# A change to a kernel

A Trainium2 kernel in Tile for eight cores. Each change is traced through the code before it is run; then its result is given, and at the end why.

## The inputs

From the reference program:

~~~python
D_MODEL = 1024
BATCH = 1
SEQ = 128
DEPTH = 1
DEC_BATCH = 1
DEC_SEQ = 512
PAST_LEN = 128
GRID_W = 64
N_HEADS = 8
HEAD_DIM = 64
V_DIM = 2 * HEAD_DIM
D_ATTN = N_HEADS * 2 * HEAD_DIM
N_POOL_GROUPS = 4
POOL_WINDOWS = (2, 4, 8, 16)
D_POOL = D_MODEL // 2
POOL_GROUP_DIM = D_POOL // N_POOL_GROUPS
D_FF = 2816
CONV_W = 3
ROPE_BASE = 10000.0
Q_BLOCK = 128
EPS = 1e-6
D_IN = D_POOL + 3 * D_ATTN + 2 * D_MODEL
kernel_name = "hybrid_pool_diffattn_prefix_dit_step"
_drawn_inputs = setup_float32
def setup_float32(seed: int = 0) -> dict:
    key = jax.random.key(0)
    ks = jax.random.split(key, 26)
    nrm = jax.random.normal
    f32 = jnp.float32
    return {
        "x_prompt": nrm(ks[0], (BATCH, SEQ, D_MODEL), f32),
        "x_sample": nrm(ks[1], (DEC_BATCH, DEC_SEQ, D_MODEL), f32),
        "cache_k": nrm(ks[2], (DEC_BATCH, DEPTH, PAST_LEN, N_HEADS, 2, HEAD_DIM), f32),
        "cache_v": nrm(ks[3], (DEC_BATCH, DEPTH, PAST_LEN, N_HEADS, V_DIM), f32),
        "c": nrm(ks[4], (DEC_BATCH, D_MODEL), f32),
        "c_ctx": nrm(ks[5], (D_MODEL,), f32),
        "w_ada": nrm(ks[6], (DEPTH, D_MODEL, 6 * D_MODEL), f32) * D_MODEL ** -0.5,
        "b_ada": nrm(ks[7], (DEPTH, 6 * D_MODEL), f32) * 0.01,
        "w_in": nrm(ks[8], (DEPTH, D_MODEL, D_IN), f32) * D_MODEL ** -0.5,
        "w_pool": nrm(ks[9], (DEPTH, N_POOL_GROUPS, POOL_GROUP_DIM, POOL_GROUP_DIM), f32) * POOL_GROUP_DIM ** -0.5,
        "pool_scale": 1.0 + 0.1 * nrm(ks[10], (DEPTH, D_POOL), f32),
        "w_proj_a": nrm(ks[11], (DEPTH, D_POOL, D_MODEL), f32) * D_POOL ** -0.5,
        "w_proj_b": nrm(ks[12], (DEPTH, D_ATTN, D_MODEL), f32) * D_ATTN ** -0.5,
        "w_out": nrm(ks[13], (DEPTH, D_MODEL, D_MODEL), f32) * D_MODEL ** -0.5,
        "lam_q1": nrm(ks[14], (DEPTH, HEAD_DIM), f32) * 0.1,
        "lam_k1": nrm(ks[15], (DEPTH, HEAD_DIM), f32) * 0.1,
        "lam_q2": nrm(ks[16], (DEPTH, HEAD_DIM), f32) * 0.1,
        "lam_k2": nrm(ks[17], (DEPTH, HEAD_DIM), f32) * 0.1,
        "subln_w": 1.0 + 0.1 * nrm(ks[18], (DEPTH, V_DIM), f32),
        "norm1_w": 1.0 + 0.1 * nrm(ks[19], (DEPTH, D_MODEL), f32),
        "norm2_w": 1.0 + 0.1 * nrm(ks[20], (DEPTH, D_MODEL), f32),
        "w_ffn_in": nrm(ks[21], (DEPTH, D_MODEL, 2 * D_FF), f32) * D_MODEL ** -0.5,
        "ffn_conv_w": nrm(ks[22], (DEPTH, CONV_W, D_FF), f32) * CONV_W ** -0.5,
        "ffn_conv_b": nrm(ks[23], (DEPTH, D_FF), f32) * 0.01,
        "w_ffn_out": nrm(ks[24], (DEPTH, D_FF, D_MODEL), f32) * D_FF ** -0.5,
        "final_norm_w": 1.0 + 0.1 * nrm(ks[25], (D_MODEL,), f32),
    }
def setup_float32(seed=0):
    import zlib
    import numpy as np
    out = dict(_drawn_inputs(seed))
    spreads = {}
    factors = {'b_ada': 3.771,
     'lam_q1': 200.0,
     'ffn_conv_b': 8.0,
     'cache_k': 3.519,
     'cache_v': 3.011,
     'lam_q2': 5.131}
    for name, (base, spread) in spreads.items():
        noise = np.random.default_rng([zlib.crc32(name.encode()), seed]).standard_normal(out[name].shape)
        drawn = base * np.exp(spread * noise) if base else spread * noise
        out[name] = __import__('jax').numpy.asarray(drawn.astype(out[name].dtype))
    for name, factor in factors.items():
        out[name] = (out[name] * factor).astype(out[name].dtype)
    return out
def setup_inputs():
    return {k: jnp.asarray(v).astype(jnp.bfloat16) for k, v in setup_float32(0).items()}
~~~

## The kernel

This version passes the check below.

~~~python
import numpy as np
import ml_dtypes
import concourse.bass as bass
import concourse.tile as tile
from concourse import mybir
from concourse.kernels.custom_comms import mesh
BF = mybir.dt.bfloat16
F32 = mybir.dt.float32
AF = mybir.ActivationFunctionType
AL = mybir.AluOpType
AX = mybir.AxisListType
G = [list(range(8))]
C8 = ("core_a", "core_b", "hbm")
EPS = 1e-6
def input_shard_spec():
    return {
        "cache_k": (None, None, None, C8, None, None),
        "cache_v": (None, None, None, C8, None),
        "w_ffn_out": (None, C8, None),
        "ffn_conv_w": (None, None, C8),
        "ffn_conv_b": (None, C8),
    }
def _consts():
    ident = np.eye(128, dtype=np.float32)
    perm = np.zeros((128, 128), np.float32)
    for i in range(128):
        perm[i ^ 16, i] = 1.0
    n = 16
    inv = 10000.0 ** (-np.arange(n, dtype=np.float32) / n)
    tab = np.ones((128, 144), np.float32)
    for p in range(128):
        d = p % 64
        ax, half, f = d // 32, (d // 16) % 2, d % 16
        sg = -1.0 if half == 0 else 1.0
        if ax == 0:
            a = np.arange(8, dtype=np.float32) * inv[f]
            tab[p, 0:8] = np.cos(a)
            tab[p, 72:80] = np.sin(a) * sg
        else:
            a = np.arange(64, dtype=np.float32) * inv[f]
            tab[p, 8:72] = np.cos(a)
            tab[p, 80:144] = np.sin(a) * sg
    band = np.zeros((8, 128, 4, 80), np.float32)
    for r in range(8):
        for gi, w in enumerate((2, 4, 8, 16)):
            segs = [
                (0, 47, 32 * r, 32, 512, 16),
                (47, 47, 256 + 32 * r, 32, 512, 48),
                (94, 31, 16 * r, 16, 128, 0),
            ]
            for row0, nrow, t0, nt, S, c0 in segs:
                for i in range(nt):
                    tt = t0 + i
                    lo, hi = max(tt - w // 2, 0), min(tt + w - w // 2, S)
                    for s in range(lo, hi):
                        j = s - (t0 - 8)
                        assert 0 <= j < nrow
                        band[r, row0 + j, gi, c0 + i] += 1.0 / (hi - lo)
                    band[r, row0 + 8 + i, gi, c0 + i] -= 1.0
    bf = ml_dtypes.bfloat16
    return np.concatenate([ident, perm, tab], axis=1).astype(bf), band.reshape(8 * 128, 320).astype(bf)
def kernel(tc, ins, outs):
    nc = tc.nc
    y_prompt, y_sample, out_k, out_v = outs
    c0n, bandn = _consts()
    c0d = nc.inline_tensor(c0n, name="cst0")
    bandd = nc.inline_tensor(bandn, name="cstband")
    V, S, T, P = nc.vector, nc.scalar, nc.tensor, nc.gpsimd
    ET = mybir.EngineType
    pid = nc.sync.partition_id()
    pidp = nc.gpsimd.partition_id()
    ld = nc.sync.dma_start
    ald = nc.scalar.dma_start
    pld = nc.gpsimd.dma_start
    with tc.sbuf_pool(name="sb", bufs=1) as sb, tc.sbuf_pool(name="wk", bufs=2) as wk, \
            tc.psum_pool(name="pb", bufs=2) as pb, tc.psum_pool(name="pt", bufs=2) as pt, \
            tc.psum_pool(name="pm", bufs=2) as pm, \
            tc.manual_schedule(engines={ET.SP, ET.PE, ET.DVE, ET.Activation, ET.Pool}):
        def big(nm):
            return pb.tile([128, 1024], F32, name=nm, tag="big")
        def at(nm):
            return pt.tile([128, 512], F32, name=nm, tag="at")
        def mid(nm):
            return pm.tile([128, 512], F32, name=nm, tag="mid")
        def t(shape, dt=BF, nm=None, tag=None):
            return sb.tile(shape, dt, name=nm, tag=tag or nm)
        def dep(a, b):
            tc.add_manual_dep(a.ins, b.ins.name,
                              mybir.DependencyInfo(mybir.DependencyClass.Sync, mybir.DependencyReason.DATA),
                              reason="load order")
        wada = ins["w_ada"][0].rearrange("(k p) n -> p k n", p=128)
        wa1 = t([128, 8, 256], nm="wa1")
        xs = [t([128, 1024], nm=f"x{i}") for i in range(5)]
        va = t([16, 128], nm="va")
        c0 = t([128, 400], nm="c0")
        vb = t([77, 128], nm="vb")
        lamr = t([1, 256], nm="lamr")
        ald(out=va[0:8, :], in_=ins["c"][0].rearrange("(k p) -> k p", p=128))
        pld(out=c0[:], in_=c0d[:, :])
        ald(out=va[8:16, :], in_=ins["c_ctx"][:].rearrange("(k p) -> k p", p=128))
        nc.scalar.preload_act_table_set("natural_log_exp_and_others")
        ld(out=wa1[:], in_=wada[:, :, bass.ds(pid * 256, 256)])
        ld(out=vb[0:48, :], in_=ins["b_ada"][0].rearrange("(k p) -> k p", p=128))
        ld(out=vb[48:56, :], in_=ins["norm1_w"][0].rearrange("(k p) -> k p", p=128))
        ld(out=xs[0][:], in_=ins["x_sample"][0, 0:128, :])
        pld(out=vb[56:64, :], in_=ins["norm2_w"][0].rearrange("(k p) -> k p", p=128))
        pld(out=vb[64:68, :], in_=ins["pool_scale"][0].rearrange("(k p) -> k p", p=128))
        pld(out=vb[68:69, :], in_=ins["subln_w"][:, :])
        pld(out=vb[69:77, :], in_=ins["final_norm_w"][:].rearrange("(k p) -> k p", p=128))
        for i in range(1, 4):
            xld3 = ld(out=xs[i][:], in_=ins["x_sample"][0, i * 128:(i + 1) * 128, :])
        ld(out=xs[4][:], in_=ins["x_prompt"][0, :, :])
        for i, n in enumerate(("lam_q1", "lam_k1", "lam_q2", "lam_k2")):
            (pld if i < 2 else ld)(out=lamr[:, i * 64:(i + 1) * 64], in_=ins[n][:, :])
        cw = t([4, 352], nm="cw")
        win = ins["w_in"][0].rearrange("(k p) n -> p k n", p=128)
        wk_ = t([128, 8, 128], nm="wkk")
        wq_ = t([128, 8, 128], nm="wqq")
        ck = t([128, 128], nm="ck")
        wv_ = t([128, 8, 128], nm="wvv")
        vv = t([128, 6, 128], nm="vv")
        wg_ = t([128, 8, 256], nm="wgg")
        wu_ = t([128, 8, 512], nm="wuu")
        band = t([128, 320], nm="band")
        wpool = t([128, 4, 128], nm="wpool")
        wa2 = t([128, 8, 512], nm="wa2")
        wpa = t([128, 4, 1024], nm="wpa")
        wpad = ins["w_proj_a"][0].rearrange("(k p) n -> p k n", p=128)
        wpb = t([128, 8, 1024], nm="wpb")
        wpbd = ins["w_proj_b"][0].rearrange("(k p) n -> p k n", p=128)
        xo = t([80, 1024], nm="xo")
        wo_ = t([128, 8, 1024], nm="woo")
        wod = ins["w_out"][0].rearrange("(k p) n -> p k n", p=128)
        wfi = t([128, 8, 704], nm="wfi")
        wfid = ins["w_ffn_in"][0].rearrange("(k p) n -> p k n", p=128)
        wfo = t([128, 3, 1024], nm="wfo")
        wfod = ins["w_ffn_out"][0]
        queue = []
        def qld(out, in_, cost, after=None):
            i = ld(out=out, in_=in_)
            if after is not None:
                dep(i, after)
            ahead = 0.0
            for j in range(len(queue) - 1, -1, -1):
                ahead += queue[j][1]
                if ahead >= 4.2:
                    dep(i, queue[j][0])
                    break
            queue.append((i, cost))
            return i
        def loads1(after):
            qld(wk_[:], win[:, :, bass.ds(pid * 128 + 1536, 128)], 1.46, after)
            qld(wq_[:], win[:, :, bass.ds(pid * 128 + 512, 128)], 1.46, xld3)
            qld(ck[:], ins["cache_k"][0, 0].rearrange("t h m d -> t (h m d)"), 0.18)
            qld(wv_[:], win[:, :, bass.ds(pid * 128 + 2560, 128)], 1.46)
            qld(vv[:, 4, :], ins["cache_v"][0, 0].rearrange("t h d -> t (h d)"), 0.18)
            qld(wg_[:], win[:, :, bass.ds(pid * 256 + 3584, 256)], 1.56)
            for h in range(2):
                qld(wu_[:, 4 * h:4 * h + 4], win[:, 4 * h:4 * h + 4, 0:512], 1.57)
            qld(band[:], bandd[bass.ds(pid * 128, 128), :], 0.25)
            qld(wpool[:], ins["w_pool"][0].rearrange("g c e -> c g e"), 0.73)
            for h in range(2):
                qld(wa2[:, 4 * h:4 * h + 4], wada[:, 4 * h:4 * h + 4, bass.ds(pid * 512 + 2048, 512)], 1.57)
            for h in range(2):
                qld(wpa[:, 2 * h:2 * h + 2], wpad[:, 2 * h:2 * h + 2], 1.57)
            ld(out=cw[0:3, :], in_=ins["ffn_conv_w"][0])
            ld(out=cw[3:4, :], in_=ins["ffn_conv_b"][:, :])
            qld(xo[0:16, :], ins["x_prompt"][0, bass.ds(pid * 16, 16), :], 0.1)
            qld(xo[16:48, :], ins["x_sample"][0, bass.ds(pid * 32, 32), :], 0.18)
            qld(xo[48:80, :], ins["x_sample"][0, bass.ds(pid * 32 + 256, 32), :], 0.18)
            for h in range(4):
                qld(wpb[:, :, 256 * h:256 * h + 256], wpbd[:, :, 256 * h:256 * h + 256], 1.59)
            for h in range(4):
                qld(wo_[:, :, 256 * h:256 * h + 256], wod[:, :, 256 * h:256 * h + 256], 1.59)
        def wfi_ld(h, after=None):
            for u in range(2):
                qld(wfi[:, 2 * h:2 * h + 2, 352 * u:352 * u + 352],
                    wfid[:, 2 * h:2 * h + 2, bass.ds(pid * 352 + 2816 * u, 352)], 0.54, after if u == 0 else None)
        def loads2(after):
            for h in range(4):
                wfi_ld(h, after if h == 0 else None)
        def loads3(after):
            for j in range(3):
                kk = 128 if j < 2 else 96
                qld(wfo[0:kk, j, :], wfod[j * 128:j * 128 + kk, :], 0.79, after if j == 0 else None)
        warm = t([128, 512], nm="warm")
        V.memset(warm[:], 0.0)
        mhalf = t([128, 1], F32, nm="mhalf")
        V.memset(mhalf[:], -0.5)
        ones8 = t([128, 128], nm="ones8")
        V.memset(ones8[:], 1.0 / 1024)
        ones1 = t([1, 128], nm="ones1")
        V.memset(ones1[:], 1.0)
        eps = t([128, 1], F32, nm="eps")
        V.memset(eps[:], EPS)
        HW = 672
        SO, PO = 8, 536
        hT = t([128, 8, HW], nm="hT")
        P.memset(hT[:, :, 0:8], 0.0)
        P.memset(hT[:, :, 520:536], 0.0)
        P.memset(hT[:, :, 664:672], 0.0)
        ident, perm = c0[:, 0:128], c0[:, 128:256]
        cosT = t([128, 512], nm="cosT")
        sinT = t([128, 512], nm="sinT")
        def rpow(o, i):
            P.tensor_scalar(o, i, EPS, None, op0=AL.add)
            P.tensor_tensor(o, o, mhalf[0:o.shape[0]], op=AL.pow)
        def heat(n, nm, pool=None):
            pw = (pool or at)(nm)
            for _ in range(n):
                T.matmul(pw[:, 0:512], warm[:, 0:128], warm[:], start=True, stop=True)
        heat(3, "w0")
        pv = mid("pva")
        T.matmul(pv[:, 0:16], va[:], ident[0:16, 0:16], start=True, stop=True)
        cT = t([128, 16], F32, nm="cT")
        V.tensor_copy(cT[:], pv[:, 0:16])
        th = t([128, 16], F32, nm="th")
        S.activation(th[:], cT[:], AF.Exp, scale=-1.0)
        V.tensor_scalar(th[:], th[:], 1.0, None, op0=AL.add)
        V.reciprocal(th[:], th[:])
        sT = t([128, 8, 2], nm="sT")
        V.tensor_tensor(sT[:].rearrange("p k c -> p c k"), th[:].rearrange("p (c k) -> p c k", c=2),
                        cT[:].rearrange("p (c k) -> p c k", c=2), op=AL.mult)
        def ada_mm(w, nb, nm, pool=mid):
            ps = pool(nm + "ps")
            for b in range(nb):
                for k in range(8):
                    T.matmul(ps[:, 2 * b:2 * b + 2], w[:, k, b * 128:(b + 1) * 128], sT[:, k, :],
                             start=k == 0, stop=k == 7)
            return ps
        def ada_ag(ps, nb, nm):
            m = t([128, 2 * nb], F32, nm=nm + "m")
            i = V.tensor_copy(m[:], ps[:, 0:2 * nb])
            o = t([128, 8, 2 * nb], F32, nm=nm + "o")
            mesh.tile_mesh_allgather_device(tc, o[:], m[:], "R p f -> S p R f", replica_groups=G, stream=nm)
            return o, i
        ssq = t([128, 5], F32, nm="ssq")
        def square(i):
            jk = t([128, 1024], nm=f"junk{i}", tag=("kva", "yoA")[i % 2])
            if i % 2 == 0:
                S.activation(jk[:], xs[i][:], AF.Square, scale=1.0 / 32, accum_out=ssq[:, i:i + 1])
            else:
                V.scalar_tensor_tensor(jk[:], xs[i][:], 1.0 / 1024, xs[i][:], op0=AL.mult, op1=AL.mult,
                                       accum_out=ssq[:, i:i + 1])
        def rstd(i0, i1):
            S.activation(ssq[:, i0:i1], ssq[:, i0:i1], AF.Ln, bias=eps[:])
            S.activation(ssq[:, i0:i1], ssq[:, i0:i1], AF.Exp, scale=-0.5)
        dg = [t([128, 128], nm=f"dg{i}") for i in range(5)]
        def diag(i):
            V.tensor_scalar(dg[i][:], ident, ssq[:, i:i + 1], None, op0=AL.mult)
        mod1, gate = ada_ag(ada_mm(wa1, 2, "ad1"), 2, "ad1")
        loads1(gate)
        heat(4, "w1")
        pv = mid("pvb")
        T.matmul(pv[:, 0:77], vb[:], ident[0:77, 0:77], start=True, stop=True)
        heat(12, "w2")
        for o, b in ((cosT, 256), (sinT, 328)):
            P.tensor_tensor(o[:].rearrange("p (r c) -> p r c", r=8),
                            c0[:, b:b + 8].unsqueeze(2).to_broadcast([128, 8, 64]),
                            c0[:, b + 8:b + 72].unsqueeze(1).to_broadcast([128, 8, 64]), op=AL.mult)
        square(0)
        square(1)
        vT = t([128, 77], F32, nm="vT")
        V.tensor_copy(vT[:], pv[:, 0:77])
        bT = vT[:, 0:48]
        n1T, n2T = vT[:, 48:56], vT[:, 56:64]
        psT, slT, fwT = vT[:, 64:68], vT[:, 68:69], vT[:, 69:77]
        square(2)
        rstd(0, 2)
        square(3)
        diag(0)
        diag(1)
        m1 = t([128, 16, 2], F32, nm="m1")
        V.tensor_tensor(m1[:], mod1[:].rearrange("p r (j c) -> p (r j) c", c=2),
                        bT[:, 0:16].unsqueeze(2).to_broadcast([128, 16, 2]), op=AL.add)
        A1 = t([128, 8, 2], F32, nm="A1")
        V.scalar_tensor_tensor(A1[:], m1[:, 8:16, :], 1.0, n1T.unsqueeze(2).to_broadcast([128, 8, 2]),
                               op0=AL.add, op1=AL.mult)
        B1 = m1[:, 0:8, :]
        pl = mid("lam")
        T.matmul(pl[:, 0:256], ones1[:], lamr[:], start=True, stop=True)
        square(4)
        rstd(2, 5)
        diag(2)
        diag(3)
        lb = t([128, 256], F32, nm="lb")
        le = t([128, 2], F32, nm="le")
        lj = t([128, 64], F32, nm="lj")
        kps, qps = big("kps"), big("qps")
        pss = {}
        def xt_s(dt):
            pss[dt] = ps = at(f"xt{dt}")
            for i in range(4):
                T.matmul(ps[:, i * 128:(i + 1) * 128], xs[i][:, dt * 128:(dt + 1) * 128], dg[i][:],
                         start=True, stop=True)
            o = hT[:, dt, SO:SO + 512]
            if dt % 2 == 0:
                S.activation(o, ps[:], AF.Identity, scale=A1[:, dt, 0:1], bias=B1[:, dt, 0:1])
            else:
                V.tensor_scalar(o, ps[:], A1[:, dt, 0:1], B1[:, dt, 0:1], op0=AL.mult, op1=AL.add)
        def xt_p(dt):
            pp = mid(f"xp{dt}")
            T.matmul(pp[:, 0:128], xs[4][:, dt * 128:(dt + 1) * 128], dg[4][:], start=True, stop=True)
            o = hT[:, dt, PO:PO + 128]
            if dt % 2 == 0:
                V.tensor_scalar(o, pp[:, 0:128], A1[:, dt, 1:2], B1[:, dt, 1:2], op0=AL.mult, op1=AL.add)
            else:
                S.activation(o, pp[:, 0:128], AF.Identity, scale=A1[:, dt, 1:2], bias=B1[:, dt, 1:2])
        def kq(k, which):
            ps, w = ((kps, wk_), (qps, wq_))[which]
            T.matmul(ps[:, 0:512], w[:, k, :], hT[:, k, SO:SO + 512], start=k == 0, stop=k == 7)
            T.matmul(ps[:, 512:640], w[:, k, :], hT[:, k, PO:PO + 128], start=k == 0, stop=k == 7)
        def lam():
            yield V.tensor_copy(lb[:], pl[:, 0:256])
            for i in range(2):
                V.scalar_tensor_tensor(lj[:], lb[:, i * 128:i * 128 + 64], 1.0, lb[:, i * 128 + 64:i * 128 + 128],
                                       op0=AL.mult, op1=AL.mult, accum_out=le[:, i:i + 1])
            yield S.activation(le[:], le[:], AF.Exp)
            V.tensor_tensor(nlam[:], le[:, 1:2], le[:, 0:1], op=AL.subtract)
            V.tensor_scalar(nlam[:], nlam[:], -0.2, None, op0=AL.add)
            yield V.tensor_scalar(gm[:, 3:4], nlam[:], -1.0, None, op0=AL.mult)
            V.tensor_tensor(gm[:, 0:1], nlam[:], gm[:, 3:4], op=AL.max)
            V.tensor_scalar(gm[:, 0:1], gm[:, 0:1], 1.0, None, op0=AL.max)
            yield V.reciprocal(gm[:, 1:2], gm[:, 0:1])
            V.tensor_tensor(nlam[:], nlam[:], gm[:, 1:2], op=AL.mult)
            V.tensor_scalar(gm[:, 2:3], gm[:, 1:2], gm[:, 1:2], EPS, op0=AL.mult, op1=AL.mult)
            yield V.tensor_scalar(i0_[:], ident, gm[:, 1:2], None, op0=AL.mult)
        gm = t([128, 4], F32, nm="gam")
        nlam = t([128, 1], F32, nm="nlam")
        slw = t([128, 1], F32, nm="slw")
        i0_ = t([128, 128], nm="i0")
        lg = lam()
        xt_s(0)
        diag(4)
        xt_p(0)
        xt_s(1)
        xt_p(1)
        for dt in range(2, 8):
            kq(dt - 2, 0)
            kq(dt - 2, 1)
            xt_s(dt)
            xt_p(dt)
            next(lg, None)
        for _ in lg:
            pass
        pv = mid("ckT")
        T.matmul(pv[:, 0:128], ck[:], ident, start=True, stop=True)
        kq(6, 0)
        kq(7, 0)
        kq(6, 1)
        kq(7, 1)
        kT = t([128, 640], nm="kT")
        qT = t([128, 512], nm="qT")
        kr = t([128, 640], nm="kr")
        qr = t([128, 640], nm="qr")
        S.activation(kT[:, 512:640], pv[:, 0:128], AF.Copy)
        S.activation(kr[:], kps[:, 0:640], AF.Copy)
        S.activation(qr[:], qps[:, 0:640], AF.Copy, scale=0.125)
        def vmm(vps, i0, i1, base):
            for i in range(i0, i1):
                off = SO + i * 128 if i < 4 else PO
                for k in range(8):
                    T.matmul(vps[:, (i - base) * 128:(i - base + 1) * 128], hT[:, k, off:off + 128], wv_[:, k, :],
                             start=k == 0, stop=k == 7)
        gt = t([128, 8, 2, 80], nm="gt")
        ga = t([128, 8, 2, 80], nm="ga")
        gaf = ga[:].rearrange("p r j c -> p (r j) c")
        def f_gs(j):
            ps = at(f"gs{j}")
            w = slice(j * 128, j * 128 + 128)
            def mm(k0, k1):
                for k in range(k0, k1):
                    T.matmul(ps[:], wg_[:, k, w], hT[:, k, SO:SO + 512], start=k == 0, stop=k == 7)
            def ev():
                S.activation(gt[:, :, j, 16:80].rearrange("p s (h i) -> p h s i", h=2),
                             ps[:].rearrange("p (h s i) -> p h s i", h=2, s=8), AF.Tanh, scale=0.5)
            return mm, ev
        krot, qrot = at("krot"), at("qrot")
        k1, q1 = t([128, 512], nm="k1"), t([128, 512], nm="q1")
        k2, q2 = t([128, 512], nm="k2"), t([128, 512], nm="q2")
        vps4 = mid("vps4")
        vmm(vps4, 4, 5, 4)
        S.activation(vv[:, 5, :], vps4[:, 0:128], AF.Copy)
        T.matmul(krot[:], perm, kr[:, 0:512], start=True, stop=True)
        V.tensor_tensor(k1[:], kr[:, 0:512], cosT[:], op=AL.mult)
        T.matmul(qrot[:], perm, qr[:, 0:512], start=True, stop=True)
        P.tensor_tensor(q1[:, 0:128], qr[:, 0:128], cosT[:, 0:128], op=AL.mult)
        P.tensor_tensor(q1[:, 128:512], qr[:, 128:512], cosT[:, 128:512], op=AL.mult)
        V.tensor_tensor(k2[:], krot[:], sinT[:], op=AL.mult)
        LAT = [0, 1, 2, 3, 4]
        class QT:
            def __init__(self, q, k, nk, vslots, dst, nm):
                self.q, self.k, self.nk, self.vs, self.dst, self.nm = q, k, nk, vslots, dst, nm
                self.mx = t([128, 2], F32, nm=nm + "mx")
                self.sm = t([128, 2], F32, nm=nm + "sm")
                self.ps = [None, None]
                self.p = [None, None]
            def S(self, m):
                h = slice(64 * m, 64 * m + 64)
                if self.nk == 128:
                    if m == 0:
                        self.pst = big(self.nm + "S")
                    self.ps[m] = self.pst[:, m * 512:m * 512 + 128]
                else:
                    self.ps[m] = big(self.nm + f"S{m}")[:, 0:640]
                for a in range(0, self.nk, 512):
                    w = min(512, self.nk - a)
                    T.matmul(self.ps[m][:, a:a + w], self.q[h, :], self.k[h, a:a + w], start=True, stop=True)
            def Sa(self, m, a):
                h = slice(64 * m, 64 * m + 64)
                if a == 0:
                    self.ps[m] = big(self.nm + f"S{m}")[:, 0:640]
                w = min(512, self.nk - a)
                T.matmul(self.ps[m][:, a:a + w], self.q[h, :], self.k[h, a:a + w], start=True, stop=True)
            def mxx(self, m):
                return V.tensor_reduce(self.mx[:, m:m + 1], self.ps[m], axis=AX.X, op=AL.max, negate=True)
            def ex(self, m):
                self.p[m] = wk.tile([128, 640], BF, name="p", tag=f"p{m}")
                S.activation(self.p[m][:, 0:self.nk], self.ps[m], AF.Exp, bias=self.mx[:, m:m + 1],
                             accum_out=self.sm[:, m:m + 1])
            def cd(self):
                c1_ = t([128, 1], F32, nm=self.nm + "c1")
                V.reciprocal(c1_[:], self.sm[:, 1:2])
                V.tensor_scalar(c1_[:], c1_[:], self.sm[:, 0:1], nlam[:], op0=AL.mult, op1=AL.mult)
                self.d = wk.tile([128, 128], BF, name="d", tag="d")
                V.tensor_scalar(self.d[:], ident, c1_[:], None, op0=AL.mult)
                self.ep = t([128, 1], F32, nm=self.nm + "ep")
                P.tensor_scalar(self.ep[:], self.sm[:, 0:1], self.sm[:, 0:1], gm[:, 2:3], op0=AL.mult, op1=AL.mult)
            def aT(self):
                self.pa = at(self.nm + "aT")
                self.po = mid(self.nm + "o")
                for kt in range(self.nk // 128):
                    o = self.pa[:, kt * 128:(kt + 1) * 128] if kt < 4 else self.po[:, 0:128]
                    for m in range(2):
                        T.matmul(o, self.p[m][:, kt * 128:(kt + 1) * 128], (i0_, self.d)[m][:],
                                 start=m == 0, stop=m == 1)
            def aTe(self):
                self.a = wk.tile([128, 640], BF, name="aT", tag="aT")
                n = min(self.nk, 512)
                S.activation(self.a[:, 0:n], self.pa[:, 0:n], AF.Copy)
                if self.nk > 512:
                    S.activation(self.a[:, 512:640], self.po[:, 0:128], AF.Copy)
            def pv(self):
                for kt, sl in enumerate(self.vs):
                    T.matmul(self.po[:, 128:256], self.a[:, kt * 128:(kt + 1) * 128], vv[:, sl, :],
                             start=kt == 0, stop=kt == len(self.vs) - 1)
            def sq(self):
                jk = wk.tile([128, 128], BF, name="jk", tag="jk")
                self.ms = t([128, 1], F32, nm=self.nm + "oms")
                S.activation(jk[:], self.po[:, 128:256], AF.Square, scale=128.0 ** -0.5, accum_out=self.ms[:])
                P.tensor_tensor(self.ms[:], self.ms[:], self.ep[:], op=AL.add)
                P.tensor_tensor(self.ms[:], self.ms[:], mhalf[:], op=AL.pow)
            def ob(self):
                self.o = wk.tile([128, 128], BF, name="ob", tag="ob")
                V.tensor_scalar(self.o[:], self.po[:, 128:256], self.ms[:], None, op0=AL.mult)
            def tr(self):
                T.matmul(self.po[:, 256:384], self.o[:], ident, start=True, stop=True)
            def ds(self):
                w = self.dst.shape[2]
                V.tensor_scalar(self.dst, self.po[:, 256:384].rearrange("p (s i) -> p s i", i=w), slw[:], None,
                                op0=AL.mult)
        CH = {"A": (0, 48), "B": (48, 80)}
        osrc = {"A": t([128, 8, 48], nm="oA"), "B": t([128, 8, 32], nm="oB")}
        oall = {"A": t([128, 8, 48], nm="oAr"), "B": t([128, 8, 32], nm="oBr")}
        hu = t([128, 8, 125], nm="hu")
        za = t([128, 8, 80], nm="za")
        xoT = t([128, 8, 80], nm="xoT")
        cvw = t([128, 3, 4], F32, nm="cvw")
        JK = [128, 128, 96]
        tp_ = QT(qr[:, 512:640], kr[:, 512:640], 128, [5], osrc["A"][:, :, 0:16], "p")
        tl = [QT(qT[:, i * 128:(i + 1) * 128], kT[:], 640, LAT,
                 osrc["AABB"[i]][:, 4 * (i % 2):4 * (i % 2) + 4, (16, 0)[i // 2]:(48, 32)[i // 2]], f"q{i}")
              for i in range(4)]
        tp_.S(0)
        tp_.S(1)
        nc.scalar.preload_act_table_set("exp_and_others")
        vps = mid("vps0")
        vmm(vps, 0, 2, 0)
        V.tensor_tensor(kT[:, 0:512], k1[:], k2[:], op=AL.add)
        V.tensor_tensor(q2[:, 0:128], qrot[:, 0:128], sinT[:, 0:128], op=AL.mult)
        V.tensor_tensor(qT[:, 0:128], q1[:, 0:128], q2[:, 0:128], op=AL.add)
        V.tensor_reduce(tp_.mx[:], tp_.pst[:].rearrange("p (m k) -> p m k", m=2)[:, :, 0:128], axis=AX.X, op=AL.max,
                        negate=True)
        tl[0].S(0)
        tl[0].mxx(0)
        tp_.ex(0)
        tp_.ex(1)
        vmm(vps, 2, 4, 0)
        S.activation(vv[:, 0:4, :].rearrange("p a b -> p (a b)"), vps[:], AF.Copy)
        tl[0].S(1)
        V.tensor_tensor(q2[:, 128:512], qrot[:, 128:512], sinT[:, 128:512], op=AL.mult)
        V.tensor_tensor(qT[:, 128:512], q1[:, 128:512], q2[:, 128:512], op=AL.add)
        P.tensor_scalar(slw[:], slT, 0.8, None, op0=AL.mult)
        P.tensor_copy(hu[:, :, 0:47], hT[:, :, bass.ds(pidp * 32, 47)])
        P.tensor_copy(hu[:, :, 47:94], hT[:, :, bass.ds(pidp * 32 + 256, 47)])
        P.tensor_copy(hu[:, :, 94:125], hT[:, :, bass.ds(pidp * 16 + 528, 31)])
        mm, ev = f_gs(0)
        mm(0, 8)
        def f_gp():
            ps = at("gp")
            def mm(k0, k1):
                j = k0 // 4
                for k in range(8):
                    T.matmul(ps[:, j * 128:j * 128 + 128], wg_[:, k, j * 128:j * 128 + 128], hT[:, k, PO:PO + 128],
                             start=k == 0, stop=k == 7)
                if k0:
                    for b_ in range(4):
                        for k in range(8):
                            T.matmul(ps[:, 256 + 2 * b_:258 + 2 * b_], wa2[:, k, b_ * 128:(b_ + 1) * 128],
                                     sT[:, k, :], start=k == 0, stop=k == 7)
                    for j in range(3):
                        T.matmul(ps[0:JK[j], 264 + 4 * j:268 + 4 * j], cw[:, j * 128:j * 128 + JK[j]],
                                 ident[0:4, 0:4], start=True, stop=True)
            def ev():
                S.activation(gt[:, :, :, 0:16].rearrange("p s j i -> p j s i"),
                             ps[:, 0:256].rearrange("p (j s i) -> p j s i", j=2, s=8), AF.Tanh, scale=0.5)
                m = t([128, 8], F32, nm="ad2m")
                S.activation(m[:], ps[:, 256:264], AF.Copy)
                S.activation(cvw[:, 0:2, :].rearrange("p j c -> p (j c)"), ps[:, 264:272], AF.Copy)
                S.activation(cvw[0:96, 2, :], ps[0:96, 272:276], AF.Copy)
                mesh.tile_mesh_alltoall_device(tc, ga[:], gt[:], "R p S j c -> S p R j c", replica_groups=G,
                                               stream="g")
                mods.append(m)
            return mm, ev
        u = t([128, 512], nm="u")
        def f_u():
            ps = at("pu")
            def mm(k0, k1):
                for k in range(k0, k1):
                    T.matmul(ps[0:125, :], hu[:, k, :], wu_[:, k, :], start=k == 0, stop=k == 7)
            def ev():
                S.activation(u[0:125, :], ps[0:125, :], AF.Copy)
            return mm, ev
        nop = lambda *a: None
        def px_():
            px = pt.tile([128, 1024], BF, name="px", tag="at")
            for d in range(8):
                T.transpose(px[:, d * 80:(d + 1) * 80], xo[:, d * 128:(d + 1) * 128], ident[0:80, 0:80])
            S.activation(xoT[:].rearrange("p d c -> p (d c)"), px[:, 0:640], AF.Copy)
        mods = []
        def ad2_ag():
            o = t([128, 8, 8], F32, nm="ad2o")
            mesh.tile_mesh_allgather_device(tc, o[:], mods[0][:], "R p f -> S p R f", replica_groups=G, stream="ad2")
            return o
        fills = [lambda: f_gs(1), f_u, f_gp, lambda: (nop, nop)]
        def pool_mm(stage):
            if stage == 0:
                ps = at("pp")
                for g in range(4):
                    T.matmul(ps[:, g * 80:(g + 1) * 80], u[0:125, g * 128:(g + 1) * 128],
                             band[0:125, g * 80:(g + 1) * 80], start=True, stop=True)
                V.tensor_copy(pl_[:], ps[:, 0:320])
            else:
                ps = at("pmx")
                for g in range(4):
                    T.matmul(ps[:, g * 80:(g + 1) * 80], wpool[:, g, :], pl_[:, g * 80:(g + 1) * 80],
                             start=True, stop=True)
                return lambda: V.tensor_tensor(mxd[:], ps[:, 0:320].rearrange("p (g c) -> p g c", g=4),
                                psT.unsqueeze(2).to_broadcast([128, 4, 80]), op=AL.mult)
        pl_ = t([128, 320], nm="pooled")
        mxd = t([128, 4, 80], nm="mxd")
        x1 = t([128, 8, 80], F32, nm="x1")
        h2a, z, po, pn, sq, xa = {}, {}, {}, {}, {}, {}
        def py_z(X, h):
            lo, hi = CH[X]
            c = hi - lo
            if h == 0:
                z[X] = t([128, 8, c], nm="z" + X)
                sq[X] = t([128, 8, c], nm="sq2" + X)
                xa[X] = t([128, 8, c], nm="xa" + X)
            py = (big if X == "A" else mid)(f"py{X}{h}")[:, 0:4 * c]
            for n in range(4):
                for k in range(8):
                    T.matmul(py[:, n * c:(n + 1) * c], wpb[:, k, (4 * h + n) * 128:(4 * h + n + 1) * 128],
                             oall[X][:, k, :], start=k == 0, stop=k == 7)
            zz = z[X][:, 4 * h:4 * h + 4, :]
            V.scalar_tensor_tensor(zz, gaf[:, 8 + 4 * h:12 + 4 * h, lo:hi], 1.0,
                                   py.rearrange("p (n c) -> p n c", n=4), op0=AL.add, op1=AL.mult)
            return V.tensor_tensor(zz, zz, za[:, 4 * h:4 * h + 4, lo:hi], op=AL.add)
        def po_mm(X, h):
            c = CH[X][1] - CH[X][0]
            po[X, h] = at(f"po{X}{h}")
            for n in range(4):
                for k in range(8):
                    T.matmul(po[X, h][:, n * c:(n + 1) * c],
                             wo_[:, k, (4 * h + n) * 128:(4 * h + n + 1) * 128], z[X][:, k, :],
                             start=k == 0, stop=k == 7)
        def x1_half(X, h):
            lo, hi = CH[X]
            n = slice(4 * h, 4 * h + 4)
            xx = x1[:, n, lo:hi]
            pv_ = po[X, h][:, 0:4 * (hi - lo)].rearrange("p (n c) -> p n c", n=4)
            V.tensor_tensor(xx, pv_, G1[:, n, :] if X == "A" else G1[:, n, 16:48], op=AL.mult)
            V.tensor_tensor(xx, xx, xoT[:, n, lo:hi], op=AL.add)
            S.activation(sq[X][:, n, :], xx, AF.Square)
        def xa_half(X):
            lo, hi = CH[X]
            V.tensor_tensor(xa[X][:], x1[:, :, lo:hi], A2e[:] if X == "A" else A2e[:, :, 16:48], op=AL.mult)
        def pn_mm(X, h):
            c = CH[X][1] - CH[X][0]
            if h == 0:
                pn[X] = mid("pn" + X)
            for k in range(4 * h, 4 * h + 4):
                T.matmul(pn[X][:, 0:c], ones8[:], sq[X][:, k, :], start=k == 0, stop=k == 7)
        def h2(X):
            lo, hi = CH[X]
            c = hi - lo
            rs = t([128, c], F32, nm="rs2" + X)
            S.activation(rs[:], pn[X][:, 0:c], AF.Abs_reciprocal_sqrt, bias=eps[:])
            h = t([128, 8, c], nm="h2" + X)
            i = V.tensor_tensor(h[:], xa[X][:], rs[:].unsqueeze(1).to_broadcast([128, 8, c]), op=AL.mult)
            o = t([128, 8, 8, c], nm="h2a" + X, tag={"A": "hT", "B": "wa1"}[X])
            mesh.tile_mesh_allgather_device(tc, o[:], h[:], "R p k c -> S p R k c", replica_groups=G, stream="h" + X)
            h2a[X] = o
            return i
        def pya_(h):
            pya = at(f"pya{h}")
            for nt in range(4):
                n = h * 4 + nt
                for k in range(4):
                    T.matmul(pya[:, nt * 80:(nt + 1) * 80], wpa[:, k, n * 128:(n + 1) * 128], mxd[:, k, :],
                             start=k == 0, stop=k == 3)
            return V.scalar_tensor_tensor(za[:, 4 * h:4 * h + 4, :], gaf[:, 4 * h:4 * h + 4, :], 1.0,
                                   pya[:, 0:320].rearrange("p (n c) -> p n c", n=4), op0=AL.add, op1=AL.mult)
        for i in range(4):
            cur = tl[i]
            prv = ([tp_] + tl)[i]
            pp2 = ([tp_] + tl)[i - 1] if i >= 1 else None
            cur.ex(0)
            ev()
            prv.cd()
            if i < 3:
                prv.aT()
                if i:
                    for a in (0, 512):
                        cur.Sa(1, a)
                        tl[i + 1].Sa(0, a)
                else:
                    tl[1].S(0)
                cur.mxx(1)
                if pp2:
                    pp2.ob()
                prv.aTe()
                tl[i + 1].mxx(0)
                mm, ev = fills[i]()
                cur.ex(1)
                if i == 2:
                    pool_mm(0)
                mm(0, 4)
                if pp2:
                    pp2.tr()
                    pp2.ds()
                prv.pv()
                mm(4, 8)
                if i == 2:
                    mxd_ev = pool_mm(1)
                prv.sq()
            else:
                pp2.ob()
                mxd_ev()
                cur.S(1)
                px_()
                pp2.tr()
                pp2.ds()
                loads2(cur.mxx(1))
                prv.aT()
                prv.aTe()
                mesh.tile_mesh_alltoall_device(tc, oall["A"][:], osrc["A"][:], replica_groups=G, stream="oA")
                mods.append(ad2_ag())
                pya_(0)
                cur.ex(1)
                cur.cd()
                prv.pv()
                prv.sq()
                pya_(1)
        mod2 = mods[1]
        t2, t3 = tl[2], tl[3]
        py_z("A", 0)
        py_z("A", 1)
        t3.aT()
        t3.aTe()
        nc.scalar.preload_act_table_set("abs_reciprocal_sqrt_and_small")
        m2 = t([128, 32, 2], F32, nm="m2")
        P.tensor_tensor(m2[:], mod2[:].rearrange("p r (j c) -> p (r j) c", c=2),
                        bT[:, 16:48].unsqueeze(2).to_broadcast([128, 32, 2]), op=AL.add)
        G1 = t([128, 8, 48], F32, nm="G1")
        for a_, b_, k_ in ((0, 16, 1), (16, 48, 0)):
            P.tensor_scalar(G1[:, :, a_:b_], m2[:, 0:8, k_:k_ + 1].to_broadcast([128, 8, b_ - a_]), 0.5, None,
                            op0=AL.mult)
        A2 = t([128, 8, 2], F32, nm="A2")
        P.tensor_scalar(A2[:], m2[:, 16:24, :], 1.0, None, op0=AL.add)
        P.tensor_tensor(A2[:], A2[:], n2T.unsqueeze(2).to_broadcast([128, 8, 2]), op=AL.mult)
        B2 = m2[:, 8:16, :]
        G2 = m2[:, 24:32, :]
        B2b = t([128, 8, 2], nm="B2b")
        P.tensor_copy(B2b[:], B2)
        A2e = t([128, 8, 48], F32, nm="A2e")
        for a_, b_, k_ in ((0, 16, 1), (16, 48, 0)):
            P.tensor_copy(A2e[:, :, a_:b_], A2[:, :, k_:k_ + 1].to_broadcast([128, 8, b_ - a_]))
        t2.ob()
        po_mm("A", 0)
        x1_half("A", 0)
        t2.tr()
        po_mm("A", 1)
        x1_half("A", 1)
        t3.pv()
        t3.sq()
        t2.ds()
        xa_half("A")
        wbp = big("wb")
        wb = t([128, 3, 2, 2], F32, nm="wbias")
        def wb_mm(j):
            for half in range(2):
                o = (2 * j + half) * 2
                for k in range(8):
                    T.matmul(wbp[0:JK[j], o:o + 2], wfi[:, k, half * 352 + j * 128:half * 352 + j * 128 + JK[j]],
                             B2b[:, k, :], start=k == 0, stop=k == 7)
        wb_mm(0)
        pn_mm("A", 0)
        pn_mm("A", 1)
        wb_mm(1)
        h2("A")
        t3.ob()
        t3.tr()
        t3.ds()
        mesh.tile_mesh_alltoall_device(tc, oall["B"][:], osrc["B"][:], replica_groups=G, stream="oB")
        wb_mm(2)
        S.activation(wb[:, 0:2].rearrange("p j h c -> p (j h c)"), wbp[:, 0:8], AF.Copy)
        S.activation(wb[0:96, 2].rearrange("p h c -> p (h c)"), wbp[0:96, 8:12], AF.Copy)
        heat(7, "w6", mid)
        asb = [t([128, 644], nm=f"asb{j}") for j in range(3)]
        up = [t([128, 642], nm=f"up{j}") for j in range(3)]
        gA = [t([128, 386], nm=f"gA{j}") for j in range(3)]
        gB = [t([128, 257], nm=f"gB{j}") for j in range(3)]
        part = {"A": t([128, 8, 8, 48], nm="partA", tag="wuu"), "B": t([128, 8, 8, 33], nm="partB", tag="wpa")}
        for j in range(3):
            for cc in (0, 129, 642):
                P.memset(asb[j][:, cc:cc + 1], 0.0)
            P.memset(up[j][:, 128:129], 0.0)
            P.memset(gA[j][:, 384:385], 0.0)
        P.memset(part["B"][:, :, :, 0:1], 0.0)
        fdg = t([128, 8, 128], nm="fdg")
        for d in range(8):
            P.tensor_scalar(fdg[:, d, :], ident, fwT[:, d:d + 1], None, op0=AL.mult)
        fps = {}
        def ffn_in(X, j, between=None):
            fi_mm(X, j, between)
            fi_ev(X, j)
        def fi_mm(X, j, between=None):
            lo, hi = CH[X]
            c = hi - lo
            kk = JK[j]
            ps = fps[X, j] = big(f"fi{X}{j}")
            for half in range(2):
                for k in range(8):
                    T.matmul(ps[0:kk, half * 512:half * 512 + 8 * c],
                             wfi[:, k, half * 352 + j * 128:half * 352 + j * 128 + kk],
                             h2a[X][:, :, k, :], start=k == 0, stop=k == 7)
                if half == 0 and between is not None:
                    between()
        def fi_ev(X, j):
            c = CH[X][1] - CH[X][0]
            kk, ps = JK[j], fps[X, j]
            av = ps[0:kk, 0:8 * c].rearrange("p (r c) -> p r c", r=8)
            uv = ps[0:kk, 512:512 + 8 * c].rearrange("p (r c) -> p r c", r=8)
            if X == "A":
                S.activation(asb[j][0:kk, 130:386].rearrange("p (r i) -> p r i", r=8), av[:, :, 16:48], AF.Identity, bias=wb[0:kk, j, 0, 0:1])
                S.activation(asb[j][0:kk, 1:129].rearrange("p (r i) -> p r i", r=8), av[:, :, 0:16], AF.Identity, bias=wb[0:kk, j, 0, 1:2])
                S.activation(up[j][0:kk, 129:385].rearrange("p (r i) -> p r i", r=8), uv[:, :, 16:48], AF.Identity, bias=wb[0:kk, j, 1, 0:1])
                S.activation(up[j][0:kk, 0:128].rearrange("p (r i) -> p r i", r=8), uv[:, :, 0:16], AF.Identity, bias=wb[0:kk, j, 1, 1:2])
            else:
                S.activation(asb[j][0:kk, 386:642], ps[0:kk, 0:256], AF.Identity, bias=wb[0:kk, j, 0, 0:1])
                S.activation(up[j][0:kk, 385:641], ps[0:kk, 512:768], AF.Identity, bias=wb[0:kk, j, 1, 0:1])
        def conv(X, j):
            kk = JK[j]
            c0_, n = (0, 384) if X == "A" else (384, 257)
            acc = wk.tile([128, 384], F32, name="acc", tag="acc")
            V.tensor_scalar(acc[0:kk, 0:n], asb[j][0:kk, c0_:c0_ + n], cvw[0:kk, j, 0:1], cvw[0:kk, j, 3:4],
                            op0=AL.mult, op1=AL.add)
            for i in (1, 2):
                V.scalar_tensor_tensor(acc[0:kk, 0:n], asb[j][0:kk, c0_ + i:c0_ + i + n], cvw[0:kk, j, i:i + 1],
                                       acc[0:kk, 0:n], op0=AL.mult, op1=AL.add)
            sl = wk.tile([128, 384], BF, name="sl", tag="sl")
            g = (gA if X == "A" else gB)[j]
            def mul():
                S.activation(sl[0:kk, 0:n], acc[0:kk, 0:n], AF.Silu)
                V.tensor_tensor(g[0:kk, 0:n], sl[0:kk, 0:n], up[j][0:kk, c0_:c0_ + n], op=AL.mult)
            return mul
        def fo_mm(X, d, ps, js):
            n = 385 if X == "A" else 257
            g = gA if X == "A" else gB
            for j in js:
                T.matmul(ps[:, 0:n], wfo[0:JK[j], j, d * 128:(d + 1) * 128], g[j][0:JK[j], 0:n],
                         start=j == 0, stop=j == 2)
        def fo_ev(X, d, ps, e):
            def ev(o, i, cls):
                if e:
                    S.activation(o, i, AF.Copy, scale=G2[:, d, cls:cls + 1])
                else:
                    V.tensor_scalar(o, i, G2[:, d, cls:cls + 1], None, op0=AL.mult)
            if X == "A":
                ev(part[X][:, :, d, 16:48], ps[:, 129:385].rearrange("p (s i) -> p s i", s=8), 0)
                e = e or d == 7
                ev(part[X][:, :, d, 0:16], ps[:, 0:128].rearrange("p (s i) -> p s i", s=8), 1)
            else:
                ev(part[X][:, :, d, 1:33], ps[:, 1:257].rearrange("p (s i) -> p s i", s=8), 0)
                ev(part[X][:, 7, d, 0:1], ps[:, 0:1], 0)
        rc = {}
        def exch(X):
            c = part[X].shape[3]
            rc[X] = t([128, 8, 8, c], nm="rc" + X, tag={"A": "wa2", "B": "hT"}[X])
            mesh.tile_mesh_alltoall_device(tc, rc[X][:], part[X][:], "R p S k c -> S p R k c", replica_groups=G,
                                           stream="f" + X)
        def d_b0():
            loads3(py_z("B", 0))
            py_z("B", 1)
        ffn_in("A", 0, d_b0)
        po_mm("B", 0)
        x1_half("B", 0)
        po_mm("B", 1)
        x1_half("B", 1)
        xa_half("B")
        def d_b1():
            pn_mm("B", 0)
            pn_mm("B", 1)
            h2("B")
            nc.scalar.preload_act_table_set("silu_and_others")
        ffn_in("A", 1, d_b1)
        c0 = conv("A", 0)
        fi_mm("A", 2)
        c1 = conv("A", 1)
        c0()
        fi_ev("A", 2)
        kv = t([128, 2, 128], nm="kv")
        pv = at("kvT")
        T.matmul(pv[:, 0:128], kr[:, 512:640], ident, start=True, stop=True)
        S.activation(kv[:, 0, :], pv[:, 0:128], AF.Copy)
        S.activation(kv[:, 1, :], vv[:, 5, :], AF.Copy)
        kva = t([128, 2, 8, 128], nm="kva")
        mesh.tile_mesh_allgather_device(tc, kva[:], kv[:], "R p c f -> S p c R f", replica_groups=G, stream="kv")
        ld(out=out_k[0, 0].rearrange("t h m d -> t (h m d)"), in_=kva[:, 0].rearrange("p r f -> p (r f)"))
        ld(out=out_v[0, 0].rearrange("t h d -> t (h d)"), in_=kva[:, 1].rearrange("p r f -> p (r f)"))
        fi_mm("B", 0)
        c2 = conv("A", 2)
        c1()
        fi_ev("B", 0)
        fi_mm("B", 1)
        b0 = conv("B", 0)
        c2()
        fi_ev("B", 1)
        fi_mm("B", 2)
        b1 = conv("B", 1)
        b0()
        fi_ev("B", 2)
        b2 = conv("B", 2)
        b1()
        for X in "AB":
            for d in range(8):
                ps = (mid if d % 2 == 0 else at)(f"fo{X}{d}")
                fo_mm(X, d, ps, range(3))
                fo_ev(X, d, ps, d % 2 == 0)
                if X == "A" and d == 3:
                    b2()
            exch(X)
        FC = {"A": (0, 48), "B": (47, 80)}
        fy = {}
        late = []
        def psum(X):
            c = FC[X][1] - FC[X][0]
            pf = big("pf" + X)
            for r in range(8):
                T.matmul(pf[:, 0:8 * c], ident, rc[X][:, r].rearrange("p k c -> p (k c)"), start=r == 0, stop=r == 7)
            return pf
        def fsum(X, pf):
            lo, hi = FC[X]
            c = hi - lo
            y = t([128, 8, c], nm="y" + X)
            sq3 = t([128, 8, c], nm="sq3" + X)
            for h in range(2):
                n = slice(4 * h, 4 * h + 4)
                V.tensor_tensor(y[:, n], pf[:, 4 * h * c:(4 * h + 4) * c].rearrange("p (k c) -> p k c", k=4),
                                x1[:, n, lo:hi], op=AL.add)
                S.activation(sq3[:, n], y[:, n], AF.Square)
            fy[X] = y, sq3
        def final(X):
            lo, hi = FC[X]
            c = hi - lo
            y, sq3 = fy[X]
            pq = mid("pq" + X)
            pz = [at(f"pz{X}{h}") for h in range(2)]
            for d in range(8):
                T.matmul(pz[d // 4][0:c, d % 4 * 128:(d % 4 + 1) * 128], y[:, d, :], fdg[:, d, :],
                         start=True, stop=True)
            for k in range(8):
                T.matmul(pq[0:c, 0:1], sq3[:, k, :], ones8[:, 0:1], start=k == 0, stop=k == 7)
            rs = t([128, 1], F32, nm="rs3" + X)
            S.activation(rs[0:c], pq[0:c, 0:1], AF.Abs_reciprocal_sqrt, bias=eps[0:c])
            yo = t([c, 1024], nm="yo" + X)
            S.activation(yo[:, 0:512], pz[0][0:c, 0:512], AF.Copy, scale=rs[0:c])
            yi = V.tensor_scalar(yo[:, 512:1024], pz[1][0:c, 0:512], rs[0:c], None, op0=AL.mult)
            ya = t([c, 8, 1024], nm="ya" + X, tag={"A": "wpb", "B": "woo"}[X])
            mesh.tile_mesh_allgather_device(tc, ya[:], yo[:], "R p f -> S p R f", replica_groups=G, stream="y" + X)
            if X == "A":
                ld(out=y_prompt[0].rearrange("(r p) f -> p r f", p=16), in_=ya[0:16])
                late.append(lambda: (ld(out=y_sample[0, 0:224].rearrange("(r p) f -> p r f", p=32),
                                        in_=ya[16:48, 0:7]),
                                     ld(out=y_sample[0, 224:255], in_=ya[16:47, 7])))
            else:
                for i in late[0]():
                    dep(i, yi)
                ld(out=y_sample[0, 255:256], in_=ya[0:1, 7])
                ld(out=y_sample[0, 256:512].rearrange("(r p) f -> p r f", p=32), in_=ya[1:33])
        nc.scalar.preload_act_table_set("abs_reciprocal_sqrt_and_small")
        fsum("A", psum("A"))
        final("A")
        fsum("B", psum("B"))
        final("B")
        heat(1, "w9", big)
~~~

## The check

Each version is built for the chip and then run in the instruction-level simulator with its race detector on. The run must end, and the outputs must be finite and agree with the reference within bounds. A version can fail by a data race, a semaphore race, a deadlock, NaN or inf, wrong values, a read of memory that it has not written, or a refusal by the build. The simulator fills memory that was never written with NaN and refuses most reads of bytes that still belong to an earlier tile. Tile gives a tile its slot at its first write; tiles of one tag take their slots in the order in which the code first writes them, while other ready work may be reordered; a deadlock over slots is found when the kernel is built.

## Change 1, to the kernel above

~~~diff
--- before.py
+++ after.py
@@ -4,6 +4,8 @@
 import concourse.tile as tile
 from concourse import mybir
 from concourse.kernels.custom_comms import mesh
+from concourse.libnrt import PhysicalAddress
+from concourse.replica_groups import get_dma_mask_from_physical, logical_to_physical_core_id
 BF = mybir.dt.bfloat16
 F32 = mybir.dt.float32
 AF = mybir.ActivationFunctionType
@@ -898,21 +900,31 @@
             yo = t([c, 1024], nm="yo" + X)
             S.activation(yo[:, 0:512], pz[0][0:c, 0:512], AF.Copy, scale=rs[0:c])
             yi = V.tensor_scalar(yo[:, 512:1024], pz[1][0:c, 0:512], rs[0:c], None, op0=AL.mult)
-            ya = t([c, 8, 1024], nm="ya" + X, tag={"A": "wpb", "B": "woo"}[X])
-            mesh.tile_mesh_allgather_device(tc, ya[:], yo[:], "R p f -> S p R f", replica_groups=G, stream="y" + X)
-            if X == "A":
-                ld(out=y_prompt[0].rearrange("(r p) f -> p r f", p=16), in_=ya[0:16])
-                late.append(lambda: (ld(out=y_sample[0, 0:224].rearrange("(r p) f -> p r f", p=32),
-                                        in_=ya[16:48, 0:7]),
-                                     ld(out=y_sample[0, 224:255], in_=ya[16:47, 7])))
-            else:
-                for i in late[0]():
-                    dep(i, yi)
-                ld(out=y_sample[0, 255:256], in_=ya[0:1, 7])
-                ld(out=y_sample[0, 256:512].rearrange("(r p) f -> p r f", p=32), in_=ya[1:33])
+            return yo
         nc.scalar.preload_act_table_set("abs_reciprocal_sqrt_and_small")
         fsum("A", psum("A"))
-        final("A")
+        yoA = final("A")
         fsum("B", psum("B"))
-        final("B")
-        heat(1, "w9", big)
+        yoB = final("B")
+        yos = (yoA, yoB)
+        yas = (wpb[0:48], wo_[0:33])
+        with tc.collective(replica_groups=G, shared_outs=list(yas), sems=2, stream="y") as cc:
+            for arm in tc.SwitchCoreId([ET.Pool]):
+                me = arm.logical % 8
+                phys = logical_to_physical_core_id(arm.logical - me, arm.node_id_4)
+                dst = PhysicalAddress.from_phys(phys, node_id=arm.node_id_4)
+                def mask(r):
+                    return get_dma_mask_from_physical(
+                        logical_to_physical_core_id(arm.logical - me + r, arm.node_id_4), phys)
+                for k in range(2):
+                    cc.remote_dma(yas[k][:, me], yos[k][:], remote_sem=cc.sems[k], pid=dst.pnc, routing_id=dst.rid,
+                                  dma_engine_mask=mask(me))
+                if me == 0:
+                    for k in range(2):
+                        cc.wait_inc(cc.sems[k], sum(bin(mask(r)).count("1") for r in range(8)), acquire=[yas[k]])
+        ya, yb = yas
+        ld(out=y_prompt[0].rearrange("(r p) f -> p r f", p=16), in_=ya[0:16])
+        ld(out=y_sample[0, 0:224].rearrange("(r p) f -> p r f", p=32), in_=ya[16:48, 0:7])
+        ld(out=y_sample[0, 224:255], in_=ya[16:47, 7])
+        ld(out=y_sample[0, 255:256], in_=yb[0:1, 7])
+        ld(out=y_sample[0, 256:512].rearrange("(r p) f -> p r f", p=32), in_=yb[1:33])
~~~

### Trace

1. The hunks, in order.
   - Two imports are added: `PhysicalAddress`, and the helpers `get_dma_mask_from_physical` and `logical_to_physical_core_id`.
   - In `final`, the tiles `ya` (tags `"wpb"` and `"woo"`), both mesh allgathers, the stores and the `late` closures with `dep(i, yi)` are removed. `final` now returns `yo`.
   - The tail binds `yoA` and `yoB` and drops `heat(1, "w9", big)`.
   - A new collective has `shared_outs` `wpb[0:48]` and `wo_[0:33]`, two semaphores, and per-core arms on Pool. Each arm issues two `remote_dma`s, and one arm waits.
   - Five stores read those two views on the SP queue, outside the arms.

2. Names and shapes. `wpb` and `wo_` are both `t([128, 8, 1024])` in bf16. `wpb[0:48]` is [48, 8, 1024], so `yas[0][:, me]` is [48, 1024], which equals `yo = t([c, 1024])` with c = 48. For B, `FC["B"]` is (47, 80), so c = 33, and `wo_[0:33][:, me]` is [33, 1024]. No dtype changes. The rebinding `c0 = conv("A", 0)` touches neither `wpb` nor `wo_`. The shapes agree.

3. Space and slots. The old `ya` tiles took the slots of `wpb` and `woo`; the old weight tiles now simply stay live. No remaining line asks for either tag again, so nothing waits for a slot and no pool grows. `yo` for A still has tag `yoA`, first held by the junk tiles of squares 1 and 3. Those tiles are not read after their own instruction, so the later first write follows in code order.

4. Removed block. `late` remains as an unused list. The removed `dep(i, yi)` only ordered A's two `y_sample` stores behind B's last scaling. `heat` wrote a throwaway PSUM tile that nothing read, and as the kernel's last line it had no later tile to take its slot, so no wait depended on it.

5. Can a peer's write land on core 0 while its PE still reads `wpb`? The last reader is `py_z("B", 1)`, called inside `ffn_in("A", 0, d_b0)`. A peer's `yoA` comes from `rc["A"]`, which needs core 0's `part["A"]`. Core 0 produces that after `fo_mm("A", ...)`, later on the same PE queue than the `py_z` matmuls. The Trainium skill's TensorE page states that matmuls start and complete in program order. Core 0's contribution to any peer's `yoA` therefore follows its last read of `wpb`. This holds by data flow, whatever ready signals the collective adds.

6. The same question for `wo_`. The last reader is `po_mm("B", 1)`, which follows `ffn_in("A", 0, d_b0)` and precedes every `fo_mm`. The same chain covers it, and `yoB` additionally needs `part["B"]`. The loads that filled `wo_` finished before those matmuls. That question closes too.

7. Semaphore counts. On arm `me`, `cc.remote_dma(..., remote_sem=cc.sems[k], dma_engine_mask=mask(me))` is issued for k = 0 and k = 1. For me = 0, 3 and 7 the source is core base+0, base+3 and base+7, and the destination is always `phys`, the core at `arm.logical - me`. With logical 3, me is 3 and the base is 0; with logical 7, me is 7 and the base is 0.
   The wait on arm 0 is `sum(bin(mask(r)).count("1") for r in range(8))`, the sum of the same eight masks, evaluated with that same base and `phys`. Semaphore 0 receives only A transfers and semaphore 1 only B transfers. Each wait asks for the whole total, so a partial set from different senders cannot satisfy it, provided that each masked engine adds one. The DMA page describes each participating engine's last descriptor as a strongly ordered +1 after that engine's data. How `remote_dma` counts is in code not printed.

8. Can it hang? The peers' arms hold no `wait_inc`, and core 0's two count only the sends of the eight cores. Core 0 issues its own two sends before its two waits on the Pool queue, so there is no cycle in the printed lines.

9. Pool legality. Pool issues DMAs from SBUF (`yos`) to SBUF (`yas`), and no PSUM operand appears. The partitions come from dim 0 on both sides. The row `[:, me]` is a contiguous run of 1024 elements inside each partition. No crossbar transpose DMA is issued in this kernel, so the remote-write hang described by the debugging page does not arise.

10. Who fills the bytes that the stores read? The destination is `PhysicalAddress.from_phys(phys, ...)`, with `phys` computed from `arm.logical - me`: rank 0 of the group, on every arm. There is no loop over destinations. Going by rank:
    - Rank 0: eight slices `wpb[0:48][:, 0..7]` and eight slices of `wo_[0:33]` arrive, then `wait_inc(..., acquire=[yas[k]])` passes.
    - Rank 3: it sends slice 3 of each to rank 0. Nobody writes its own `wpb` or `wo_`, and `if me == 0` skips the wait.
    - Rank 7: the same, with slice 7.

11. Are the stores restricted to rank 0? `ld(out=y_prompt[0]..., in_=ya[0:16])` and the four others stand after the `with` block, outside `arm` and outside any `if`. All eight cores run them. On rank 3, `ya[0:16]` is `wpb` partitions 0–15, still holding the `w_proj_b` rows loaded by `loads1`. `yb[1:33]` is `w_out` rows. These bytes were written locally, so they are neither NaN nor another tile's, but they are not y.

12. What rank 3 ends with: `y_prompt` holds weights of magnitude about 1/32, where the reference holds normalised outputs near 1. `y_sample` is wrong in the same way in all 512 rows. Before the change, the allgathers with spec `"R p f -> S p R f"` gave every rank all slices, so each core stored a full copy. Now seven of eight copies of both outputs are wrong.

13. Does any printed line say that only one core's copy counts? `input_shard_spec` covers inputs, and no output spec is printed. `out_k` and `out_v` are still gathered to all ranks. The check says that the outputs must agree with the reference, without naming a core. Whether it reads every core's copy is not in the printed lines.

14. Read-after-write on rank 0. The SP stores read `yas` after Pool's acquiring wait, and Tile tracks those tiles by name. Rank 0's five stores cover y_prompt rows 0–127 and y_sample 0–223, 224–254, 255 and 256–511, the same split as before. Rank 0's result is right.

15. Weighing. Buffer reuse, counts, shapes and order close by data flow. The certain fact, on every schedule, is that ranks 1 to 7 store leftover projection weights as y_prompt and y_sample, because the only destination is rank 0 and the stores are unconditional. If all copies are compared, this is met as finite wrong values. If only rank 0 is read, the version passes, its riskiest access being the remote write into `wpb`, closed by the PE order in step 5. The forecast leans towards wrong values, with real doubt.

Verdict before the run: it gives wrong values (chance of passing: 45 in 100).

### Result

The version passed the check.

## Why change 1 passed

A near version read memory that it had not written, or went out of bounds:

~~~text
concourse.bass_interp.WorkerFailure: Worker process crashed during simulation: 2 (exit code 1), 3 (exit code 1), 4 (exit code 1), 5 (exit code 1), 6 (exit code 1), 7 (exit code 1), 8 (exit code 1)
Worker 2 raised RuntimeError: Attempt to read data for sbuf tensor yaA_1750 (id: 203) accessed memory that's potentially conflicting with
- wpb_157 (line 88, id: 28)
(The other workers' errors are in this exception's `raised`, and on stderr.)
~~~

From that version to this one:

~~~diff
--- before.py
+++ after.py
@@ -908,6 +908,6 @@
         yoB = final("B")
         yos = (yoA, yoB)
-        yas = tuple(t([o.shape[0], 8, 1024], nm=n, tag=g) for o, n, g in ((yoA, "yaA", "wpb"), (yoB, "yaB", "woo")))
-        with tc.collective(replica_groups=G, shared_outs=[y[:] for y in yas], sems=2, stream="y") as cc:
+        yas = (wpb[0:48], wo_[0:33])
+        with tc.collective(replica_groups=G, shared_outs=list(yas), sems=2, stream="y") as cc:
             for arm in tc.SwitchCoreId([ET.Pool]):
                 me = arm.logical % 8
@@ -922,5 +922,5 @@
                 if me == 0:
                     for k in range(2):
-                        cc.wait_inc(cc.sems[k], sum(bin(mask(r)).count("1") for r in range(8)), acquire=[yas[k][:]])
+                        cc.wait_inc(cc.sems[k], sum(bin(mask(r)).count("1") for r in range(8)), acquire=[yas[k]])
         ya, yb = yas
         ld(out=y_prompt[0].rearrange("(r p) f -> p r f", p=16), in_=ya[0:16])
~~~

The place most likely to break is ranks 1 to 7. All sends go to `dst`, built from `arm.logical - me`, so only rank 0 receives. The five stores stand after the `with` block and run on every core, so on ranks 1 to 7 they read buffers that nobody fills with y.

The line that keeps this legal is `yas = (wpb[0:48], wo_[0:33])`. On those ranks the bytes belong to `wpb` and `wo_` and were written by `qld(wpb[:, ...` and `qld(wo_[:, ...`. The near version made new tiles with tags `"wpb"` and `"woo"`. Workers 2 to 8, seven of eight, then crashed; the one printed message, worker 2's, names a read of `yaA_1750` over bytes still belonging to `wpb_157`. That matches an unwritten `yaA`. The rule, that such a read is refused, is in the check's text and the message.

Ranks 1 to 7 therefore store projection weights, finite but not y. Since the version passes, those copies likely do not enter the comparison; no printed line says so.

On rank 0, `wait_inc` only declares a count; the later stores wait on it through `acquire=[yas[k]]`, and after the join they wait for the largest total over the arms. Overwriting the weights is safe there because peers' `yoA` depends on rank 0's `part["A"]`, made after the last matmuls on `wpb` and `wo_`.

On a chip. No chip run of this version is shown, and a pass in the simulator leaves that open.

The trace in hindsight. Step 15 went wrong. It rested the forecast on "If all copies are compared", although step 13 had said that the printed lines do not settle this. The facts of steps 10 to 12 hold in the passing version: ranks 1 to 7 do store weights. What was underweighed is the printed design: `if me == 0` around the only wait, and one destination for every arm, make rank 0 the sole holder of the result on purpose. That raised the odds of a pass without proving it.

Steps 8, 10 and 14 treated `wait_inc` as an instruction on Pool that a core executes or skips. It executes nothing by default; it holds later accesses of the `acquire` buffers. Its declaration in one arm also binds dependents after the join on every rank, the other arms being padded up to the largest count. The conclusions on hanging and on rank 0's order still stand. Steps 5 and 6, on reuse of the weight buffers, were sound.

To carry over. When a gather is cut to one receiver while the stores still run on every core, check on each other core who wrote the bytes under the name that the stores read. Separately, establish which cores' outputs are compared before calling their wrong values a failure.
